# A change to a kernel

A Trainium2 kernel in raw Bass. Each change is traced through the code before it is run; then its result is given, and at the end why.

## The inputs

From the reference program:

~~~python
D_MODEL = 1024
BATCH = 1
SEQ = 256
DEPTH = 2
CHUNK = 64
Q_BLOCK = 128
EPS = 1e-6
A_HEADS = 8
A_HEAD_DIM = 64
A_WIDTH = A_HEADS * A_HEAD_DIM
KV_LATENT = 128
IDX_HEADS = 8
IDX_DIM = 64
TOPK_MAX = 256
B_WIDTH = D_MODEL - A_WIDTH
B_GROUPS = 4
B_GROUP_DIM = B_WIDTH // B_GROUPS
SGU_CHUNK = 128
POOL_WINDOWS = (2, 4, 8, 16)
C_GROUPS = len(POOL_WINDOWS)
C_GROUP_DIM = D_MODEL // C_GROUPS
N_GROUPS = 4
EXPERTS_PER_GROUP = 8
N_EXPERTS = N_GROUPS * EXPERTS_PER_GROUP
TOP_K_IN_GROUP = 2
D_EXPERT = 256
IN_SIZES = (A_WIDTH, KV_LATENT, IDX_HEADS * IDX_DIM, IDX_DIM, IDX_HEADS, B_WIDTH, B_WIDTH)
D_IN = sum(IN_SIZES)
IN_OFFSETS = tuple(int(o) for o in np.cumsum(IN_SIZES)[:-1])
N_EVEN = (DEPTH + 1) // 2
N_ODD = DEPTH // 2
kernel_name = "hybrid_dsa_sgu_pool_hmoe_trunk"
_drawn_inputs = setup_inputs
def setup_inputs(seed: int = 0) -> dict:
    key = jax.random.key(seed)
    ks = iter(jax.random.split(key, 32))
    f32 = jnp.float32
    D = D_MODEL
    def nrm(shape, scale):
        return jax.random.normal(next(ks), shape, f32) * scale
    def gain(shape):
        return 1.0 + 0.02 * jax.random.normal(next(ks), shape, f32)
    return {
        "x": nrm((BATCH, SEQ, D), 1.0),
        "c": nrm((BATCH, D), 1.0),
        "w_mod": nrm((DEPTH, D, 6 * D), 0.5 * D ** -0.5),
        "b_mod": nrm((DEPTH, 6 * D), 0.02),
        "norm_mix": gain((DEPTH, D)),
        "norm_ffn": gain((DEPTH, D)),
        "w_in": nrm((N_EVEN, D, D_IN), D ** -0.5),
        "kv_norm": gain((N_EVEN, KV_LATENT)),
        "w_kv_up": nrm((N_EVEN, KV_LATENT, 2 * A_HEAD_DIM), KV_LATENT ** -0.5),
        "sgu_norm": gain((N_EVEN, B_WIDTH)),
        "w_s": nrm((N_EVEN, B_GROUPS, SGU_CHUNK, SGU_CHUNK), SGU_CHUNK ** -0.5),
        "b_s": gain((N_EVEN, B_GROUPS, SGU_CHUNK)),
        "w_o": nrm((N_EVEN, D, D), D ** -0.5),
        "w_pool": nrm((N_ODD, C_GROUPS, C_GROUP_DIM, C_GROUP_DIM), C_GROUP_DIM ** -0.5),
        "pool_scale": gain((N_ODD, D)),
        "w_gr": nrm((DEPTH, D, N_GROUPS), D ** -0.5),
        "b_gr": nrm((DEPTH, N_GROUPS), 0.01),
        "w_er": nrm((DEPTH, D, N_EXPERTS), D ** -0.5),
        "b_er": nrm((DEPTH, N_EXPERTS), 0.01),
        "w_gate": nrm((DEPTH, N_EXPERTS, D, D_EXPERT), D ** -0.5),
        "w_up": nrm((DEPTH, N_EXPERTS, D, D_EXPERT), D ** -0.5),
        "w_down": nrm((DEPTH, N_EXPERTS, D_EXPERT, D), D_EXPERT ** -0.5),
        "norm_out": gain((D,)),
    }
def setup_inputs(seed=0):
    import zlib
    import numpy as np
    out = dict(_drawn_inputs(seed))
    spreads = {}
    factors = {'norm_mix': 3.066,
     'norm_ffn': 4.151,
     'kv_norm': 8.0,
     'sgu_norm': 8.0,
     'b_s': 7.337,
     'pool_scale': 5.902,
     'b_gr': 5.43,
     'b_er': 6.461,
     'norm_out': 2.812}
    for name, (base, spread) in spreads.items():
        noise = np.random.default_rng([zlib.crc32(name.encode()), seed]).standard_normal(out[name].shape)
        drawn = base * np.exp(spread * noise) if base else spread * noise
        out[name] = __import__('jax').numpy.asarray(drawn.astype(out[name].dtype))
    for name, factor in factors.items():
        out[name] = (out[name] * factor).astype(out[name].dtype)
    return out
~~~

## The kernel

This version passes the check below. Parts that the changes do not touch are left out, as marked.

~~~python
from contextlib import ExitStack
import concourse.bass as bass
from concourse import mybir
F32 = mybir.dt.float32
F32R = mybir.dt.float32r
I32 = mybir.dt.int32
ALU = mybir.AluOpType
ACT = mybir.ActivationFunctionType
AX = mybir.AxisListType.X
P = 128
EPS = 1e-6
CHUNK = 64
# ... lines 13 to 16 left out
def trunk(nc, x, c, w_mod, b_mod, norm_mix, norm_ffn, w_in, kv_norm, w_kv_up, sgu_norm, w_s, b_s, w_o,
          w_pool, pool_scale, w_gr, b_gr, w_er, b_er, w_gate, w_up, w_down, norm_out, out):
    T, D = x.shape[1:]
    L, NE, _, FE = w_gate.shape
# ... lines 21 to 25 left out
    HALF = 512
# ... lines 27 to 35 left out
    with ExitStack() as ctx:
# ... lines 37 to 41 left out
        XS = 4
        ring = sb("ring", [P, CH * KT * HALF])
        dn_w = sb("dn_w", [P, 2, FT, D])
        UT = 2
        UN = KT // UT
        parts = sb("parts", [P, 2, 2, UT, HALF], F32R)
# ... lines 48 to 51 left out
        gates = sb("gates", [P, 4, D])
# ... lines 53 to 55 left out
        before = sb("before", [P, P])
        slot_no = sb("slot_no", [P, SLOTS])
        rows = sb("rows", [9, D])
# ... lines 59 to 83 left out
        def gu_at(s):
            return ring[:, s * KT * HALF:(s + 1) * KT * HALF].rearrange("p (w k f) -> p w k f", w=2, k=KT)
# ... lines 86 to 107 left out
        xn_parts = parts[:].rearrange("p b h k n -> p (b h k n)").rearrange("p (h t d) -> p h t d", h=2, t=TT)
# ... lines 109 to 117 left out
        act_s = hflat[:, 1024:1536].rearrange("p (b t f) -> p b t f", b=2, t=FT)
        actT = hflat[:, 1536:1792].rearrange("p (b t s) -> p b t s", b=2, t=FT)
        PAD = 16
        hp, sA, sB = ar(0, 2176, k=8), ar(2176, 2176, k=8), ar(4352, 2176, k=8)
        wpool = dn_w[:, 0].rearrange("p t d -> p (t d)").rearrange("p (g t n) -> p g t n", g=4, t=2)
        def v3(a, n):
            return rt[:, a:a + TT * n].rearrange("p (t n) -> p t n", t=TT)
        rt_gd, rt_ge, rt_dd, rt_q, rt_m = rt[:, 74:82], rt[:, 82:90], rt[:, 260:262], rt[:, 262:264], rt[:, 110:112]
# ... lines 126 to 134 stand in the diff
        def arrivals(n):
            return 16 * sum(chunk_dmas[i] for i in range(n % CH, n + 1, CH))
# ... lines 137 to 143 stand in the diff
        names = """c_in x_in early_in small_in late_in consts c_tanh csb_ready
            chunk_done acc_dve scaled acc_pool xn_part1 xn_part2 wpool_in mod_kept col_done col_kept ab_ready
            square_sum mean_sq inv_rms xn_ready xT_done hT_act hT_dve x_ready
            ws_turned wsT_copied wsT_ready gain_row gain_ready
            qi_done qi_kept kv_sq kv_ms kv_inv wkv_ready kv_ready kt_turned kiT_ready kvnT_ready
            kup_done kup_kept q_done q_kept v_done v_kept v_poly v_tanh ln_ms ln_inv vln_ready
            u_done u_kept u_poly u_tanh u_ready score_done score_relu score_added
            att_done att_shift att_exp att_ready p_turned pT_ready pv_done cat_act cat_dve
            mix_done sgu_done bT_ready
            lg_done g_shift e_group e_pair_in e_pair asg_ready tot_done tot_ready off_done
            sel_ready comb_ready xg_done xg_act xg_dve win_ready comb_turned combT_ready
            row_done pool_ready y_turned ysl_act ysl_dve out_ready out_stored dve_own pool_own""".split()
        S = {n: sem(n) for n in names}
        chunk_in = [sem(f"chunk_in{i}") for i in range(CH)]
        gu_in = [[sem(f"gu_in{l}_{i}") for i in range(XS)] for l in range(L)]
        dn_in = [[sem(f"dn_in{l}_{i}") for i in range(2)] for l in range(L)]
        E = [{n: sem(f"{n}{l}") for n in ("xw_part1", "xw_ready", "part1_ready", "parts_ready", "unit_done", "part2_kept",
                                          "gu_ready", "gu_tanh", "gl_ready", "act_ready", "act_turned", "actT_ready",
# ... lines 162 to 169 stand in the diff
        def _(sp):
            sp.dma_start(cs[:, 0, :], c.rearrange("b (p k) -> p (b k)", p=P)).then_inc(S["c_in"], 16)
            for t in range(TT):
                sp.dma_start(x_res[:, t, :], x[0, t * P:(t + 1) * P, :]).then_inc(S["x_in"], 16)
            win_in = w_in[0].rearrange("(p k) n -> p k n", k=KT)
            def chunk(n):
                kind, what = plan[n]
                dst, arrived = chunk_at(n), chunk_in[n % CH]
                if kind == "mod":
                    l, v = mods[what // 2]
                    a = v * D + (what % 2) * HALF
                    sp.dma_start(dst, w_mod[l].rearrange("(p k) n -> p k n", k=KT)[:, :, a:a + HALF]).then_inc(arrived, 16)
                elif kind == "out":
                    sp.dma_start(dst, w_o[0].rearrange("(k p) n -> p k n", p=P)[:, :, what * HALF:(what + 1) * HALF]
                                 ).then_inc(arrived, 16)
                elif what == "kv":
                    sp.dma_start(dst[:, :, 0:LAT], win_in[:, :, KV0:KV0 + LAT]).then_inc(arrived, 16)
                    sp.dma_start(dst[:, :, LAT:LAT + 72], win_in[:, :, KI0:KI0 + 72]).then_inc(arrived, 16)
                else:
                    a = {"qi": QI0, "q": Q0, "v": V0, "u": U0}[what]
                    sp.dma_start(dst, win_in[:, :, a:a + HALF]).then_inc(arrived, 16)
            for n in range(FIRST):
# ... lines 192 to 194 left out
            def gate_up(l, s, e):
                for w, src in enumerate((w_gate, w_up)):
                    sp.dma_start(gu_at(s)[:, w], src[l][bass.ds(e, 1)].rearrange("o (p k) f -> p (o k) f", k=KT)
                                 ).then_inc(gu_in[l][s], 16)
            def down(l, b, e):
                sp.dma_start(dn_w[:, b], w_down[l][bass.ds(e, 1)].rearrange("o (p t) d -> p (o t) d", t=FT)
                             ).then_inc(dn_in[l][b], 16)
            def expert_at(j):
                return sp.value_load(eid_i[0:1, bass.ds(j, 1)], min_val=0, max_val=NE - 1)
# ... lines 204 to 210 stand in the diff
                        down(l, j % 2, j - 2)
                sp.wait_ge(S["win_ready"], l + 1)
                groups = sp.value_load(grp_i[0:1, l:l + 1], min_val=0, max_val=(PASSES - 1) * NE // XS) + NE // XS
                with sp.Fori(1, groups) as i:
# ... lines 215 to 221 stand in the diff
                sp.wait_ge(E[l]["down_done"], groups * XS - 3)
                down(l, 0, NE - 2)
                sp.wait_ge(E[l]["down_done"], groups * XS - 2)
                down(l, 1, NE - 1)
                if l == 0:
                    for n in range(FIRST, len(plan)):
                        if n < FIRST + XS:
                            sp.wait_ge(E[l]["parts_ready"], groups * (XS * UN) + UN * (n - FIRST + 1 - XS))
# ... lines 230 to 232 left out
                        if n == FIRST + 1:
# ... lines 234 to 240 left out
        def _(pool):
# ... lines 242 to 256 left out
            for n, (dst, src) in enumerate(((bias_col[:, 0], b_mod[0].rearrange("(v p k) -> p v k", v=6, k=KT)),
# ... lines 258 to 260 left out
                             (rows[0:1], b_mod[0:1, 2 * D:3 * D]), (rows[1:2], b_mod[0:1, 5 * D:6 * D]),
                             (rows[2:3], b_mod[1:2, 2 * D:3 * D]), (rows[3:4], b_mod[1:2, 5 * D:6 * D]),
                             (rows[4:5], pool_scale[0:1]), (rows[5:6], norm_out.rearrange("(o d) -> o d", o=1)),
                             (rows[6:7], norm_mix[1:2]), (rows[7:9], b_mod[1, 0:2 * D].rearrange("(v d) -> v d", v=2)),
# ... lines 265 to 270 left out
                pool.dma_start(dst, src, allow_slow_non_contiguous=True).then_inc(S["early_in" if n < EARLY else "small_in"], 16)
                if n == EARLY - 1:
                    power(0)
            for l in range(L):
                for dst, src in ((wroute[:, l, :, 0:NG], w_gr[l].rearrange("(p k) n -> p k n", k=KT)),
# ... lines 276 to 278 left out
                    pool.dma_start(dst, src).then_inc(S["late_in"], 16)
# ... lines 280 to 297 left out
            def add_up(ms):
                for m in ms:
                    w = chunk_at(chunk_no["mod", m])
                    pool.wait_ge(S["scaled"], BY_POOL.index(m) + 1)
                    done(pool.tensor_tensor(w[:, 0:4, :], w[:, 0:4, :], w[:, 4:8, :], ALU.add))
                    done(pool.tensor_tensor(w[:, 0:2, :], w[:, 0:2, :], w[:, 2:4, :], ALU.add))
                    pool.tensor_tensor(w[:, 0, :], w[:, 0, :], w[:, 1, :], ALU.add).then_inc(S["acc_pool"], 1)
            def split_tokens(l):
                pool.wait_ge(S["xn_part1"], l + 1)
                for t in range(TT):
                    ins = pool.tensor_tensor(xn_parts[:, 1, t], xn[:, t, :], xn_parts[:, 0, t].bitcast(F32), ALU.subtract)
                ins.then_inc(S["xn_part2"], 1)
            def gates_by_slot(l):
                pool.wait_ge(S["sel_ready"], l + 1)
                for t in range(TT):
                    pool.tensor_scalar(comb2[:, t, :], slot_no[:], slot2[:, t:t + 1], gate2[:, t:t + 1], ALU.is_equal, ALU.mult)
                    done(pool.tensor_scalar(comb[:, t, :], slot_no[:], slot1[:, t:t + 1], gate1[:, t:t + 1], ALU.is_equal, ALU.mult))
                    ins = pool.tensor_tensor(comb[:, t, :], comb[:, t, :], comb2[:, t, :], ALU.add)
                ins.then_inc(S["comb_ready"], 1)
# ... lines 317 to 329 stand in the diff
        def _(pe):
            def arrived(key):
                n = chunk_no[key]
                pe.wait_ge(chunk_in[n % CH], arrivals(n))
                return chunk_at(n)
            def turned(src, t, k, natural):
                return src[:, t, k * P:(k + 1) * P] if natural else src[:, t, :].rearrange("p (q k) -> p k q", k=KT)[:, k]
# ... lines 337 to 345 stand in the diff
                    pe.wait_ge(S["pT_ready"], 6)
                wide = vec in GATE
                o = bank[m % 2][:, :] if wide else bank[m % 2][0:1, :]
                if vec in ROW_BIAS:
                    r = ROW_BIAS[vec]
                    pe.matmul(o, row_sel[:, r, :] if wide else ident[0:9, r:r + 1],
                              rows[:, half * HALF:(half + 1) * HALF], start=True, stop=False)
                for k in range(on_pe(m)):
                    pe.matmul(o, csb[:, k, :] if wide else cs[:, 2, k:k + 1], w[:, k, :],
                              start=(k == 0 and vec not in ROW_BIAS), stop=False)
                if m in BY_POOL:
                    pe.wait_ge(S["acc_pool"], BY_POOL.index(m) + 1)
                else:
                    pe.wait_ge(S["acc_dve"], by_dve.index(m) + 1)
                ins = pe.matmul(o, ones[:] if wide else ones[:, 0:1], w[:, 0 if m in BY_POOL else KT - 1, :],
                                start=(on_pe(m) == 0 and vec not in ROW_BIAS), stop=True)
# ... lines 362 to 370 stand in the diff
                waiting = None
                for m in ms:
                    mod_chunk(m)
                    if waiting is not None:
                        column(waiting)
                        waiting = None
                    if m % 2 and mods[m // 2] in columns:
                        waiting = columns.index(mods[m // 2])
                if waiting is not None:
                    column(waiting)
            def turn(n, natural=False):
                pe.wait_ge(S["xn_ready"], n + 1)
                for kk in range(4):
                    for k in (2 * kk, 2 * kk + 1):
                        for t in range(TT):
                            a = (k % 2) * T + t * P
                            ins = pe.transpose(bank[2 + kk][:, a:a + P], turned(xn, t, k, natural), ident[:])
# ... lines 388 to 403 left out
            mod_run(range(0, 4))
            hT_ready(1)
            by_channel(("in", "qi"), (6, 7), S["qi_done"])
            w = arrived(("in", "kv"))
# ... lines 408 to 414 left out
            mod_run(range(4, 6))
# ... lines 416 to 436 left out
            head_units(qiT, kiT, (3, 4, 6), S["score_done"], S["score_relu"])
            for g in range(4):
                ins = pe.transpose(bank[7][:, g * P:(g + 1) * P], ws_raw[:, g, :], ident[:])
            ins.then_inc(S["ws_turned"], 1)
            for k in range(KT):
                ins = pe.matmul(bank[2][:, k:k + 1], rows[:, k * P:(k + 1) * P], ident[0:9, 6:7], start=True, stop=True)
            ins.then_inc(S["gain_row"], 1)
# ... lines 444 to 450 stand in the diff
                for k in range(KT):
# ... lines 452 to 457 stand in the diff
            for t in range(TT):
                ins = pe.matmul(bank[2][:, T + t * P:T + (t + 1) * P], kvnT[:, t * P:(t + 1) * P], wkv[:, 2, :],
                                start=True, stop=True)
            ins.then_inc(S["kup_done"], 1)
            pe.wait_ge(S["score_relu"], 6)
            pe.wait_ge(S["q_kept"], 1)
            by_channel(("in", "u"), (6, 5), S["u_done"])
            mod_run(range(8, 10))
# ... lines 466 to 477 left out
            def turn_p(v):
# ... lines 479 to 482 left out
                for i in range(4):
                    src = att0[:, 4 * v + i, :] if v < 2 else att1[:, 2 * (v - 2) + i % 2, (i // 2) * P:(i // 2 + 1) * P]
                    ins = pe.transpose(b[:, i * P:(i + 1) * P], src, ident[:])
# ... lines 486 to 492 left out
            pe.wait_ge(S["mod_kept"], 10)
# ... lines 494 to 515 left out
            def route(l):
                mod_run((range(10, 12), range(18, 21))[l])
                turn(2 * l + 1)
                if l == 1:
                    mod_run(range(21, 22))
# ... lines 521 to 537 left out
                pe.matmul(b[:, 192:192 + NE], tot[0:NE, :], before[0:NE, 0:NE], start=True, stop=True).then_inc(S["off_done"], 1)
                pe.wait_ge(S["sel_ready"], l + 1)
                pe.wait_ge(S["xn_part2"], l + 1)
                for k in range(KT):
                    if k >= 4:
                        pe.wait_ge(S["xg_dve" if k % 2 else "xg_act"], 4 * l + (k - 4) // 2 + 1)
                    for t in range(TT):
                        for part in range(2):
# ... lines 546 to 552 stand in the diff
                def unit(j, b, u):
                    if u == 0:
                        pe.wait_ge(e["xw_ready"], j + 1)
                        if not isinstance(j, int) or j >= 2:
                            pe.wait_ge(e["gu_ready"], j - 1)
                    pe.wait_ge(e["parts_ready"], j * UN + (u + 1))
                    for i in range(UT):
                        k = UT * u + i
                        for part in range(2):
                            ins = pe.matmul(bank[b % 2][:, :], xw[:, b % 2, k].rearrange("p h s -> p (h s)"), parts[:, u % 2, part, i, :],
# ... lines 563 to 569 left out
                def down(j, b, loaded, quarter):
                    if quarter == 0:
                        pe.wait_ge(dn_in[l][b % 2], loaded)
# ... lines 573 to 583 left out
                def group(i):
                    for b in range(XS):
                        j = i * XS + b
                        last = i * XS + (b - 1), (b - 1) % XS
                        loaded = i * (8 * XS) + 16 * ((b - 1) // 2 + 1)
                        first = isinstance(i, int) and j == 0
                        unit(j, b, 0)
                        unit(j, b, 1)
                        if not first:
                            turn_act(*last)
                        unit(j, b, 2)
                        if not first:
                            down(*last, loaded, 0)
                            down(*last, loaded, 1)
                        unit(j, b, 3)
                        if not first:
                            down(*last, loaded, 2)
# ... lines 601 to 607 stand in the diff
                turn_act(groups * XS - 1, XS - 1)
                for quarter in range(4):
                    down(groups * XS - 1, XS - 1, groups * (8 * XS), quarter)
# ... lines 611 to 617 stand in the diff
                    for t in range(TT):
                        a = (s % 2) * T + t * P
                        ins = pe.transpose(bank[6 + s // 2][:, a:a + P], comb[:, t, s * P:(s + 1) * P], ident[:])
                    if s % 2:
                        ins.then_inc(S["comb_turned"], 1)
                for s in range(4):
                    for half in range(2):
                        if s >= 2:
# ... lines 626 to 642 left out
            mod_run(range(12, 14))
            combine(0)
            mod_run(range(14, 16))
            turn(2, natural=True)
            mod_run(range(16, 18))
# ... lines 648 to 658 left out
            for half in range(2):
                ins = pe.matmul(bank[2 + half][:, :], row_sel[:, 4, :], rows[:, half * HALF:(half + 1) * HALF],
# ... lines 661 to 665 left out
            for half in range(2):
                ins = pe.matmul(bank[2 + half][:, :], row_sel[:, 5, :], rows[:, half * HALF:(half + 1) * HALF],
                                start=True, stop=True)
            ins.then_inc(S["row_done"], 1)
        @block.scalar
        def _(act):
            def mod_run(ms):
                for m in ms:
                    vec, half = mods[m // 2], m % 2
                    act.wait_ge(S["chunk_done"], chunk_no["mod", m] + 1)
                    at = slice(half * HALF, (half + 1) * HALF)
# ... lines 677 to 683 stand in the diff
                            act.copy(raw_col[:, v, :], bank[1][:, 0:KT]).then_inc(S["col_kept"], 1)
            def scale(ms):
                for m in ms:
                    n = chunk_no["mod", m]
                    act.wait_ge(chunk_in[n % CH], arrivals(n))
                    for k in range(KT):
                        w = chunk_at(n)[:, k, :]
                        ins = act.activation(w, w, ACT.Identity, scale=cs[:, 2, k:k + 1])
# ... lines 692 to 709 left out
            mod_run(range(0, 4))
            modulated(0, 0, 0, hT)
            flat = lambda v: v.rearrange("p a b -> p (a b)")
            for i, ready in enumerate((S["qi_done"], None)):
                if ready is not None:
                    act.wait_ge(ready, 1)
                else:
                    act.wait_ge(S["chunk_done"], chunk_no["in", "qi"] + 1)
                act.copy(flat(qiT[:, 2 * i:2 * i + 2, :]), bank[6 + i][:, :]).then_inc(S["qi_kept"], 1)
            act.wait_ge(S["chunk_done"], chunk_no["in", "kv"] + 1)
# ... lines 720 to 722 left out
            mod_run(range(4, 6))
            act.wait_ge(S["early_in"], 16 * EARLY)
            for w in range(2):
                for i in range(2):
                    ins = act.copy(wkv[:, 1 + w, i * HD:(i + 1) * HD], wkv[:, 0, w * HD:(w + 1) * HD])
# ... lines 728 to 731 left out
                    act.wait_ge(S["score_added"], u - 1)
                act.activation(relu[:, u % 2, :], bank[(3, 4, 6)[u % 3]][:, :], ACT.Relu, scale=HD ** -0.5
                               ).then_inc(S["score_relu"], 1)
            act.wait_ge(S["ws_turned"], 1)
            act.copy(flat(wsT), bank[7][:, :]).then_inc(S["wsT_copied"], 1)
            for i, b in enumerate((5, 7)):
                if i == 0:
                    act.wait_ge(S["q_done"], 1)
# ... lines 740 to 746 stand in the diff
                else:
# ... lines 748 to 753 stand in the diff
            act.activation(flat(gtmp), flat(gtmp), ACT.Tanh, scale=GELU_C).then_inc(S["v_tanh"], 1)
            act.wait_ge(S["ws_turned"], 1)
            act.wait_ge(S["score_done"], 6)
            for i, b in enumerate((6, 5)):
                if i == 0:
                    act.wait_ge(S["u_done"], 1)
                else:
                    act.wait_ge(S["chunk_done"], chunk_no["in", "u"] + 1)
                act.copy(flat(uT[:, 2 * i:2 * i + 2, :]), bank[b][:, :])
                act.activation(flat(usq[:, 2 * i:2 * i + 2, :]), bank[b][:, :], ACT.Square).then_inc(S["u_kept"], 1)
            mod_run(range(8, 10))
# ... lines 765 to 773 left out
            def keep_p(v):
# ... lines 775 to 780 left out
                if v < 2:
                    act.copy(pT0[:, v * 512:(v + 1) * 512], b[:, :]).then_inc(S["pT_ready"], 1)
                else:
                    a = 2 * (v - 2) * P
                    act.copy(pT1[:, :, a:a + 2 * P], b[:, :].rearrange("p (s q) -> p s q", s=2)).then_inc(S["pT_ready"], 1)
            def keep_heads(t):
                act.wait_ge(S["pv_done"], 2 * t + 1)
                act.copy(catT[0:HD, 0:4, t * P:(t + 1) * P], bank[3][0:HD, :].rearrange("p (k q) -> p k q", k=4)
# ... lines 789 to 791 left out
            scale((10, 11))
            def route(l):
                mod_run((range(10, 12), range(18, 19))[l])
                squares(2 * l + 1)
                if l == 1:
                    mod_run(range(19, 22))
                modulated(2 * l + 1, l, 2, hT)
# ... lines 799 to 805 stand in the diff
                act.wait_ge(S["e_pair_in"], l + 1)
                act.activation(rt_q, rt_dd, ACT.Exp).then_inc(S["e_pair"], 1)
                for k in range(0, KT, 2):
# ... lines 809 to 815 stand in the diff
                def window(j, b):
                    start = act.value_load(win_i[0:1, bass.ds(j, 1)], min_val=0, max_val=SLOTS)
                    if not isinstance(j, int) or j >= 2:
                        act.wait_ge(e["unit_done"], j * UN - UN)
# ... lines 820 to 829 stand in the diff
                    if not isinstance(j, int) or j >= 2:
                        act.wait_ge(e["gu_ready"], j - 1)
                    act.copy(part2[:, b % 2, :], bank[b % 2][WIN:2 * WIN, :]).then_inc(e["part2_kept"], 1)
                def tanh(j, b):
                    act.wait_ge(e["gu_ready"], j + 1)
                    if not isinstance(j, int) or j >= 2:
                        act.wait_ge(e["act_ready"], j - 1)
                    act.activation(th[:, b % 2, :], gu[:, b % 2, 0:FE], ACT.Tanh, scale=0.5).then_inc(e["gu_tanh"], 1)
                def keep_act(j, b):
# ... lines 839 to 841 left out
                    act.copy(actT[:, b % 2], bank[2 + b % 2][:, 0:FT * P].rearrange("p (t s) -> p t s", t=FT)[:, :, 0:WIN]).then_inc(e["actT_ready"], 1)
                def keep_y(j, b, signal):
# ... lines 844 to 847 left out
                    act.copy(yT[:, 0:4, bass.ds(start, WIN)], bank[4 + 2 * (b % 2)][:, 0:4 * WIN].rearrange("p (k s) -> p k s", k=4)
                             ).then_inc(signal, 1)
                def group(i):
                    for b in range(XS):
                        j, loaded = i * XS + b, i * 32 + 32
# ... lines 853 to 855 left out
                        first_parts(j, b, 0, loaded)
                        if n >= 1:
                            keep_part2(*last)
                        first_parts(j, b, 1, loaded)
                        if n >= 1:
                            tanh(*last)
                        first_parts(j, b, 2, loaded)
                        if n >= 1:
                            keep_act(*last)
                        first_parts(j, b, 3, loaded)
# ... lines 866 to 879 left out
            def combine(l):
                for i in range(2):
                    act.wait_ge(S["comb_turned"], 2 * l + i + 1)
                    act.copy(flat(combT[:, 2 * i:2 * i + 2, :]), bank[6 + i][:, :]).then_inc(S["combT_ready"], 1)
                for s in range(4):
                    act.wait_ge(S["y_turned"], 8 * l + 2 * s + 1)
                    act.copy(ysl[:, s, 0:HALF], bank[2 * (s % 2)][:, :]).then_inc(S["ysl_act"], 1)
            route(0)
            experts(0)
            mod_run(range(12, 14))
# ... lines 890 to 892 left out
            mod_run(range(14, 16))
            modulated(2, 1, 0, hp[:, :, PAD:PAD + T])
            scale((18,))
            mod_run(range(16, 18))
# ... lines 897 to 902 left out
        def _(dve):
# ... lines 904 to 909 left out
            tt, ts, stt = dve.tensor_tensor, dve.tensor_scalar, dve.scalar_tensor_tensor
# ... lines 911 to 918 left out
            def scale_shift(n, l, which):
                sh, sc = (l, which // 2 * 3), (l, which // 2 * 3 + 1)
                dve.wait_ge(S["col_kept"], columns.index(sc) + 1)
                a, s = raw_col[:, columns.index(sc), :], raw_col[:, columns.index(sh), :]
# ... lines 923 to 925 left out
                else:
                    done(tt(ab[:, l, which + 1, :], s, bias_col[:, l, sh[1], :], ALU.add))
                    done(stt(ab[:, l, which, :], a, 1.0, bias_col[:, l, sc[1], :], ALU.add, ALU.add))
                g = {(0, 0): 0, (0, 2): 1, (1, 2): 2, (1, 0): 3}[l, which]
                tt(ab[:, l, which, :], ab[:, l, which, :], gain_col[:, g, :], ALU.mult).then_inc(S["ab_ready"], 1)
# ... lines 931 to 936 left out
            def residual(gate, parts, tmp):
                for n, (t, half, b, ready, value) in enumerate(parts):
                    dve.wait_ge(ready, value)
                    at = slice(half * HALF, (half + 1) * HALF)
                    y = tmp[:, (n % 2) * HALF:(n % 2 + 1) * HALF]
                    done(tt(y, bank[b][:, :], gates[:, gate, at], ALU.mult))
                    ins = tt(x_res[:, t, at], x_res[:, t, at], y, ALU.add)
# ... lines 944 to 947 left out
            def add_up(ms):
                for m in ms:
                    n = chunk_no["mod", m]
                    dve.wait_ge(chunk_in[n % CH], arrivals(n))
                    w = chunk_at(n)
                    done(ts(w[:, KT - 1, :], w[:, KT - 1, :], cs[:, 2, KT - 1:KT], None, ALU.mult))
                    for k in range(on_pe(m), KT - 1):
                        ins = stt(w[:, KT - 1, :], w[:, k, :], cs[:, 2, k:k + 1], w[:, KT - 1, :], ALU.mult, ALU.add)
                        if k < KT - 2:
                            done(ins)
                    ins.then_inc(S["acc_dve"], 1)
# ... lines 959 to 961 left out
            dve.tensor_copy(csb, cs[:, 2, :].unsqueeze(2).to_broadcast([P, KT, P])).then_inc(S["csb_ready"], 1)
            normed(0)
            add_up(range(0, 4))
# ... lines 965 to 967 left out
            add_up(range(4, 6))
            dve.wait_ge(S["kv_sq"], 1)
            ts(stat[:, 8:10], stat[:, 6:8], 1.0 / LAT, EPS, ALU.mult, ALU.add).then_inc(S["kv_ms"], 1)
            for t in range(TT):
                a = t * 200 + LAT
                dve.tensor_copy(kidup[:, t, :].rearrange("p (r d) -> p r d", r=2),
                                bank[2][:, a:a + HD].unsqueeze(1).to_broadcast([P, 2, HD]))
# ... lines 975 to 1000 left out
            def gelu_poly(sq, v, after):
                done(ts(sq, sq, GELU_A, 1.0, ALU.mult, ALU.add))
                tt(sq, sq, v, ALU.mult).then_inc(after, 1)
# ... lines 1004 to 1012 left out
            add_up(range(6, 8))
# ... lines 1014 to 1021 left out
            add_up(range(8, 10))
# ... lines 1023 to 1031 left out
            for t in range(TT):
                ins = ts(vtk[:, t, :], vtk[:, t, :], rt[:, 680 + 2 * t:681 + 2 * t], stat[:, 18 + t:19 + t],
                         ALU.subtract, ALU.mult)
# ... lines 1035 to 1037 left out
            def shift(u):
# ... lines 1039 to 1042 left out
                for i, (h, a) in enumerate(zip(heads, views)):
# ... lines 1044 to 1069 left out
            for g in range(4):
                src = bank[3 + g // 2][:, (g % 2) * T:(g % 2 + 1) * T].rearrange("p (n i) -> p n i", n=2)
                ins = stt(catT[:, 4 + g, :].rearrange("p (n i) -> p n i", n=2), src, sgug[:, g:g + 1],
                          bsb[:, g, :].unsqueeze(1).to_broadcast([P, 2, P]), ALU.mult, ALU.add)
# ... lines 1074 to 1080 left out
            def first_max(oh, src, mx, eq, n):
                done(dve.tensor_reduce(mx, src, AX, ALU.max))
                wide = mx.unsqueeze(2).to_broadcast([P, TT, n])
                done(tt(eq, src, wide, ALU.is_equal))
                done(tt(eq, eq, rank[:, 8 - n:8].unsqueeze(1).to_broadcast([P, TT, n]), ALU.mult))
                done(dve.tensor_reduce(rt_m, eq, AX, ALU.max))
                done(tt(oh, eq, rt_m.unsqueeze(2).to_broadcast([P, TT, n]), ALU.is_equal))
            def route(l):
                if l == 1:
                    add_up((20,))
                normed(2 * l + 1)
                if l == 1:
                    add_up((21,))
# ... lines 1094 to 1098 left out
                for t in range(TT):
                    ins = tt(lg[:, t, :], bank[6][:, t * 64:t * 64 + RCOLS], broute[:, l, :], ALU.add)
# ... lines 1101 to 1103 left out
                tt(v3(74, NG), lg[:, :, 0:NG], gmax.unsqueeze(2).to_broadcast([P, TT, NG]), ALU.subtract).then_inc(S["g_shift"], 1)
                el = rt[:, 112:176].rearrange("p (t g e) -> p t g e", t=TT, g=NG)
                for t in range(TT):
                    ins = tt(el[:, t], lg[:, t, NG:RCOLS].rearrange("p (g e) -> p g e", g=NG),
                             ohg[:, t, :].unsqueeze(2).to_broadcast([P, NG, EG]), ALU.mult)
# ... lines 1109 to 1115 left out
                tt(rt_dd, m2, m1, ALU.subtract).then_inc(S["e_pair_in"], 1)
                for oh, a in ((oh1, asg1), (oh2, asg2)):
                    for t in range(TT):
                        ins = tt(a[:, t].rearrange("p (g e) -> p g e", g=NG), ohg[:, t, :].unsqueeze(2).to_broadcast([P, NG, EG]),
                                 oh[:, t, :].unsqueeze(1).to_broadcast([P, NG, EG]), ALU.mult)
                done(ins)
                tt(asg[:], asg1, asg2, ALU.add).then_inc(S["asg_ready"], 1)
# ... lines 1123 to 1129 left out
                done(tt(g1, pg, rt[:, 264:266], ALU.mult))
                done(tt(g2, g1, rt_q, ALU.mult))
# ... lines 1132 to 1138 left out
                done(tt(pos, bank[7][:, 0:2 * NE].rearrange("p (t e) -> p t e", t=TT),
                        off.unsqueeze(1).to_broadcast([P, TT, NE]), ALU.add))
                slot = [slot1, slot2]
                for n, a in enumerate((asg1, asg2)):
                    done(tt(a, a, pos, ALU.mult))
# ... lines 1144 to 1164 left out
                       ALU.mult, ALU.add).then_inc(S["xg_dve"], 1)
            def experts(l):
                e = E[l]
                def window(j, b):
                    start = dve.value_load(win_i[0:1, bass.ds(j, 1)], min_val=0, max_val=SLOTS)
                    dve.wait_ge(e["xw_part1"], j + 1)
                    tt(xw[:, b % 2, :, 1, :], xgT[:, :, bass.ds(start, WIN)], xw[:, b % 2, :, 0, :].bitcast(F32), ALU.subtract
                       ).then_inc(e["xw_ready"], 1)
# ... lines 1173 to 1179 stand in the diff
                    if not isinstance(j, int) or j >= 2:
                        dve.wait_ge(e["act_ready"], j - 1)
                    tt(gu[:, b % 2, :], bank[b % 2][0:WIN, :], part2[:, b % 2, :], ALU.add).then_inc(e["gu_ready"], 1)
                def silu_mul(j, b):
                    dve.wait_ge(e["gu_tanh"], j + 1)
                    dve.wait_ge(e["gu_ready"], j + 1)
                    g, u = gu[:, b % 2, 0:FE], gu[:, b % 2, FE:2 * FE]
                    stt(gl[:, b % 2, :], th[:, b % 2, :], 1.0, g, ALU.add, ALU.mult).then_inc(e["gl_ready"], 1)
# ... lines 1188 to 1227 left out
            def combine(l):
# ... lines 1229 to 1231 left out
                if l == 0:
                    add_up(range(14, 16))
# ... lines 1234 to 1237 left out
            add_up(range(12, 14))
# ... lines 1239 to 1248 left out
            src, dst = hp, sA
            for g in range(4):
                step, win = 2 ** g, 2 ** (g + 1)
                done(tt(dst[:, 2 * g:KT, PAD:PAD + T], src[:, 2 * g:KT, PAD:PAD + T],
                        src[:, 2 * g:KT, PAD - step:PAD + T - step], ALU.add))
                y, h = dst[:, 2 * g:2 * g + 2, PAD:PAD + T], hp[:, 2 * g:2 * g + 2, PAD:PAD + T]
                done(stt(hT[:, 2 * g:2 * g + 2, win - 1:T], y[:, :, win - 1:T], 1.0 / win, h[:, :, win - 1:T], ALU.mult, ALU.subtract))
                for i in range(2):
                    done(tt(y[:, i, 0:win - 1], y[:, i, 0:win - 1], edge[:, 0:win - 1], ALU.mult))
# ... lines 1258 to 1264 stand in the diff
                ins = tt(gates[:, 2, at], gates[:, 2, at], bank[2 + half][:, :], ALU.mult)
            done(ins)
            residual(2, [(i % 2, i // 2, 4 + i, S["mix_done"], 6 + i + 1) for i in range(4)], ar(8192, 1024))
            route(1)
            experts(1)
            combine(1)
            normed(4, write=False)
            dve.wait_ge(S["row_done"], 2)
            for t in range(TT):
                for half in range(2):
                    at = slice(half * HALF, (half + 1) * HALF)
                    ins = stt(xn[:, t, at], x_res[:, t, at], stat[:, 4 + t:5 + t], bank[2 + half][:, :], ALU.mult, ALU.mult)
# ... lines 1277 to 1279 left out
def kernel(**inputs):
# ... lines 1281 to 1285 left out
    for name in INPUTS:
        a = np.ascontiguousarray(inputs[name])
        arrays[f"in_{name}"] = a
        args.append(nc.dram_tensor(f"in_{name}", a.shape, mybir.dt.from_np(a.dtype), kind="ExternalInput").ap())
    out = nc.dram_tensor("out_0", inputs["x"].shape, F32, kind="ExternalOutput").ap()
# ... lines 1291 to 1293 left out
~~~

## The check

Each version is built for the chip and then run in the instruction-level simulator with its race detector on. The run must end, and the outputs must be finite and agree with the reference within bounds. A version can fail by a data race, a semaphore race, a deadlock, NaN or inf, wrong values, a read of memory that it has not written, or a refusal by the build. The simulator fills memory that was never written with NaN and refuses most reads of bytes that still belong to an earlier tile.

## Change 1, to the kernel above

~~~diff
--- before.py
+++ after.py
@@ -126,9 +126,10 @@
         asg1, asg2, asg, tot = v3(270, NE), v3(334, NE), v3(398, NE), rt[:, 526:526 + P]
         bank = [ctx.enter_context(nc.psum_tensor(f"bank{i}", [P, 512], F32)) for i in range(8)]
         mods = [(l, v) for l in range(L) for v in range(6)]
-        plan = [("mod", m) for m in range(4)] + [("in", "qi"), ("in", "kv"), ("mod", 4), ("mod", 5), ("in", "q"), ("mod", 6),
-                ("mod", 7), ("in", "v"), ("in", "u"), ("mod", 8), ("mod", 9), ("out", 0), ("out", 1)]
-        plan += [("mod", m) for m in range(10, 24)]
+        plan = [("mod", m) for m in range(4)] + [("in", "qi"), ("in", "kv"), ("mod", 4), ("mod", 5), ("in", "q"), ("in", "v"),
+                ("mod", 6), ("mod", 7), ("in", "u"), ("mod", 8), ("mod", 9), ("out", 0), ("out", 1)]
+        plan += [("mod", m) for m in (10, 11, 22, 23, *range(12, 22))]
+        turn_of = {m: i for i, m in enumerate(m for kind, m in plan if kind == "mod")}
         FIRST = plan.index(("mod", 12))
         chunk_no = {key: n for n, key in enumerate(plan)}
         chunk_dmas = [2 if key == ("in", "kv") else 1 for key in plan]
@@ -137,7 +138,9 @@
         GATE = {(0, 2): 0, (0, 5): 1, (1, 2): 2, (1, 5): 3}
         def on_pe(m):
             return 3 if m < 4 or 12 <= m < 16 else 5 if m in (20, 21) else 0
-        BY_POOL = [10, 11, 16, 17, 18, 19, 22, 23]
+        def row_at(m):
+            return gates[0:1, 3, :] if m < 12 else rows[0:1, :]
+        BY_POOL = [10, 11, 22, 23, 16, 17, 18, 19]
         by_dve = [m for m in range(24) if m not in BY_POOL]
         columns = [v for v in mods if v not in GATE]
         ROW_BIAS = {(0, 2): 0, (0, 5): 1, (1, 2): 2, (1, 5): 3, (1, 0): 7, (1, 1): 8}
@@ -162,8 +165,8 @@
                                           "down_done", "y_act", "y_dve", "y_last_act", "y_last_dve")} for l in range(L)]
         def head_at(place):
             return 2 * (place % (H // 2)) + place // (H // 2)
-        def xslot(j):
-            return (FIRST + j) % XS
+        def xslot(l, j):
+            return ((FIRST, len(plan))[l] + j) % XS
         EARLY, SMALL, LATE = 4, 14, 4 * L
         block = ctx.enter_context(nc.Block())
         @block.sync
@@ -204,7 +207,7 @@
             for l in range(L):
                 for j in range(XS):
                     sp.wait_ge(S["chunk_done"], (FIRST, len(plan))[l] - CH + 1 + j)
-                    gate_up(l, xslot(j), j)
+                    gate_up(l, xslot(l, j), j)
                     if l == 1 and j == 2:
                         sp.wait_ge(S["mix_done"], 10)
                     if j >= 2:
@@ -215,7 +218,7 @@
                     for b in range(XS):
                         e = expert_at(i * XS + b)
                         sp.wait_ge(E[l]["parts_ready"], i * (XS * UN) + UN * (b + 1 - XS))
-                        gate_up(l, xslot(b), e)
+                        gate_up(l, xslot(l, b), e)
                         e = expert_at(i * XS + (b - 2))
                         sp.wait_ge(E[l]["down_done"], i * XS + (b - 3))
                         down(l, b % 2, e)
@@ -317,13 +320,13 @@
             add_up((10, 11))
             power(1)
             split_tokens(0)
+            add_up((22, 23))
             gates_by_slot(0)
             add_up((16, 17))
             power(2)
             add_up((18, 19))
             power(3)
             split_tokens(1)
-            add_up((22, 23))
             gates_by_slot(1)
             power(4)
         @block.tensor
@@ -337,9 +340,10 @@
             def mod_chunk(m):
                 vec, half = mods[m // 2], m % 2
                 w = arrived(("mod", m))
-                if m >= 2:
-                    pe.wait_ge(S["mod_kept"], m - 1)
-                    before_it = mods[(m - 2) // 2]
+                i = turn_of[m]
+                if i >= 2:
+                    pe.wait_ge(S["mod_kept"], i - 1)
+                    before_it = next(mods[x // 2] for x in turn_of if turn_of[x] == i - 2)
                     if m % 2 and before_it in columns:
                         pe.wait_ge(S["col_kept"], columns.index(before_it) + 1)
                 if m == 11:
@@ -362,9 +366,9 @@
                 ins.then_inc(S["chunk_done"], 1)
             def column(v):
                 vec = columns[v]
-                pe.wait_ge(S["mod_kept"], 2 * mods.index(vec) + 2)
+                pe.wait_ge(S["mod_kept"], turn_of[2 * mods.index(vec) + 1] + 1)
                 for k in range(KT):
-                    src = turned(gates[0:1, 3:4, :], 0, k, natural=vec in ((1, 0), (1, 1)))
+                    src = turned(row_at(2 * mods.index(vec)).unsqueeze(1), 0, k, natural=vec in ((1, 0), (1, 1)))
                     ins = pe.matmul(bank[1][:, k:k + 1], src, ones[0:1, 0:1], start=True, stop=True)
                 ins.then_inc(S["col_done"], 1)
             def mod_run(ms):
@@ -444,7 +448,6 @@
             pe.wait_ge(S["kvnT_ready"], 1)
             pe.wait_ge(S["wsT_copied"], 1)
             by_channel(("in", "q"), (5, 7), S["q_done"])
-            mod_run(range(6, 8))
             pe.wait_ge(S["score_relu"], 5)
             w = arrived(("in", "v"))
             for t in range(TT):
@@ -452,6 +455,7 @@
                     ins = pe.matmul(bank[3 + t][:, :], hT[:, k, t * P:(t + 1) * P], w[:, k, :],
                                     start=(k == 0), stop=(k == KT - 1))
                 ins.then_inc(S["v_done"] if t == 0 else S["chunk_done"], 1)
+            mod_run(range(6, 8))
             pe.wait_ge(S["gain_ready"], 1)
             pe.wait_ge(S["wkv_ready"], 1)
             pe.matmul(bank[2][:, 0:T], wkv[:, 1, :], kvnT, start=True, stop=True)
@@ -546,7 +550,7 @@
                             ins = pe.matmul(bank[2 + k % 4][:, :], turned(xn_parts[:, part], t, k, False), sel[:, t, :],
                                             start=(t == 0 and part == 0), stop=(t == TT - 1 and part == 1))
                     ins.then_inc(S["xg_done"], 1)
-                if l == 1:
+                if l == 0:
                     mod_run(range(22, 24))
             def experts(l):
                 e = E[l]
@@ -601,7 +605,7 @@
                             down(*last, loaded, 3)
                 pe.wait_ge(S["win_ready"], l + 1)
                 groups = pe.value_load(grp_i[0:1, l:l + 1], min_val=0, max_val=(PASSES - 1) * NE // XS) + NE // XS
-                pe.wait_ge(S["mod_kept"], 12 * (l + 1))
+                pe.wait_ge(S["mod_kept"], (14, 24)[l])
                 group(0)
                 with pe.Fori(1, groups) as i:
                     group(i)
@@ -611,7 +615,7 @@
             def combine(l):
                 pe.wait_ge(E[l]["y_last_act"], 1)
                 pe.wait_ge(E[l]["y_last_dve"], 1)
-                pe.wait_ge(S["mod_kept"], 14 if l == 0 else 24)
+                pe.wait_ge(S["mod_kept"], (16, 24)[l])
                 pe.wait_ge(S["col_kept"], 5 if l == 0 else 8)
                 pe.wait_ge(S["comb_ready"], l + 1)
                 for s in range(4):
@@ -677,7 +681,7 @@
                     if vec in GATE:
                         act.copy(gates[:, GATE[vec], at], bank[m % 2][:, :]).then_inc(S["mod_kept"], 1)
                     else:
-                        act.copy(gates[0:1, 3, at], bank[m % 2][0:1, :]).then_inc(S["mod_kept"], 1)
+                        act.copy(row_at(m)[:, at], bank[m % 2][0:1, :]).then_inc(S["mod_kept"], 1)
                         if half:
                             v = columns.index(vec)
                             act.wait_ge(S["col_done"], v + 1)
@@ -740,7 +744,6 @@
                 else:
                     act.wait_ge(S["chunk_done"], chunk_no["in", "q"] + 1)
                 act.copy(flat(qT[:, 2 * i:2 * i + 2, :]), bank[b][:, :]).then_inc(S["q_kept"], 1)
-            mod_run(range(6, 8))
             for t in range(TT):
                 if t == 0:
                     act.wait_ge(S["v_done"], 1)
@@ -748,6 +751,7 @@
                     act.wait_ge(S["chunk_done"], chunk_no["in", "v"] + 1)
                 act.copy(vtk[:, t, :], bank[3 + t][:, :])
                 act.activation(gtmp[:, t, :], bank[3 + t][:, :], ACT.Square).then_inc(S["v_kept"], 1)
+            mod_run(range(6, 8))
             act.wait_ge(S["kup_done"], 1)
             act.copy(arena[:, 11008:11520], bank[2][:, :]).then_inc(S["kup_kept"], 1)
             act.wait_ge(S["v_poly"], 1)
@@ -799,7 +803,7 @@
                 for t in range(TT):
                     ins = act.copy(xn_parts[:, 0, t], xn[:, t, :])
                 ins.then_inc(S["xn_part1"], 1)
-                if l == 1:
+                if l == 0:
                     scale((22, 23))
                 act.wait_ge(S["g_shift"], l + 1)
                 act.activation(rt_ge, rt_gd, ACT.Exp).then_inc(S["e_group"], 1)
@@ -809,7 +813,7 @@
                     act.wait_ge(S["xg_done"], KT * l + k + 1)
                     act.activation(xgT[:, k, 0:SLOTS], bank[2 + k % 4][:, :], ACT.Identity,
                                    scale=ab[:, l, 2, k:k + 1], bias=ab[:, l, 3, k:k + 1]).then_inc(S["xg_act"], 1)
-                if l == 1:
+                if l == 0:
                     mod_run(range(22, 24))
             def experts(l):
                 e = E[l]
@@ -820,10 +824,10 @@
                     act.copy(xw[:, b % 2, :, 0, :], xgT[:, :, bass.ds(start, WIN)]).then_inc(e["xw_part1"], 1)
                 def first_parts(j, b, u, loaded):
                     if u == 0:
-                        act.wait_ge(gu_in[l][xslot(b)], loaded)
+                        act.wait_ge(gu_in[l][xslot(l, b)], loaded)
                     if not isinstance(j, int) or j * UN + u >= 2:
                         act.wait_ge(e["unit_done"], j * UN + (u - 1))
-                    act.copy(parts[:, u % 2, 0].rearrange("p k (w f) -> p w k f", w=2), gu_at(xslot(b))[:, :, UT * u:UT * u + UT, :]
+                    act.copy(parts[:, u % 2, 0].rearrange("p k (w f) -> p w k f", w=2), gu_at(xslot(l, b))[:, :, UT * u:UT * u + UT, :]
                              ).then_inc(e["part1_ready"], 1)
                 def keep_part2(j, b):
                     act.wait_ge(e["unit_done"], j * UN + UN)
@@ -1173,7 +1177,7 @@
                 def second_parts(j, b, u):
                     dve.wait_ge(e["part1_ready"], j * UN + (u + 1))
                     first, second = (parts[:, u % 2, h].rearrange("p k (w f) -> p w k f", w=2) for h in range(2))
-                    tt(second, gu_at(xslot(b))[:, :, UT * u:UT * u + UT, :], first.bitcast(F32), ALU.subtract
+                    tt(second, gu_at(xslot(l, b))[:, :, UT * u:UT * u + UT, :], first.bitcast(F32), ALU.subtract
                        ).then_inc(e["parts_ready"], 1)
                 def add_parts(j, b):
                     dve.wait_ge(e["part2_kept"], j + 1)
@@ -1258,7 +1262,7 @@
                 tt(hT[:, 2 * g:2 * g + 2, 0:win - 1], y[:, :, 0:win - 1], h[:, :, 0:win - 1], ALU.subtract
                    ).then_inc(S["pool_ready"], 1)
                 src, dst = dst, (sB if g % 2 == 0 else sA)
-            dve.wait_ge(S["mod_kept"], 18)
+            dve.wait_ge(S["mod_kept"], turn_of[17] + 1)
             dve.wait_ge(S["row_done"], 1)
             for half in range(2):
                 at = slice(half * HALF, (half + 1) * HALF)
~~~

### Trace

1. The diff, hunk by hunk.
 - plan: v before mod 6, 7; mod 22, 23 before mod 12; new `turn_of`.
 - `row_at`: row staging in gates[0:1,3] for m<12, in rows[0:1] after; `BY_POOL` reordered.
 - `xslot(l, j)` in sync, scalar and vector code.
 - Pool: `add_up((22, 23))` moved up.
 - `mod_chunk` and `column`: counts by turn.
 - PE and Act: `mod_run(range(6, 8))` after v; 22, 23 in route(0); Act `scale((22, 23))` in route(0).
 - Waits on mod_kept: experts (14, 24), combine (16, 24), vector `turn_of[17] + 1`.

2. Plan numbers. 0-3 mods 0-3, 4 qi, 5 kv, 6-7 mods 4-5, 8 q, 9 v, 10-11 mods 6-7, 12 u, 13-14 mods 8-9, 15-16 out, 17-18 mods 10-11, 19-20 mods 22-23, 21-30 mods 12-21. FIRST goes from 19 to 21 and the length stays 31. Turns: mods 0-11 keep 0-11, 22 is 12, 23 is 13, 12 is 14, 17 is 19, 21 is 23. kv stays at place 5, so `chunk_dmas` still gives it two DMAs.

3. Does each engine consume in plan order, since chunk_done counts it? PE runs q, v, then 6, 7, u, 8, 9; route(0) runs 10, 11, then 22, 23; then 12 on, and 18-21 in route(1). That is the plan. Act waits `chunk_no["mod", m] + 1` and makes its copies in the same order, so mod_kept counts turns.

4. Ring slots. CH is in a left-out line; the wait `- CH + 1 + j` fits xslot only if CH equals XS = 4, as in the passing code. Old FIRST 19 and 31 are both 3 mod 4, which explains the old single formula. Now 21 gives 1 and 31 gives 3.
 For l=0, j=0, the wait is 18, chunk 17 done, slot 17%4 = 1 = xslot(0,0). For j=3 it is 21, chunk 20, slot 0 = xslot(0,3). For l=1, j=0, it is 28, chunk 27, slot 3 = xslot(1,0).
 Afterwards chunk 21+b reuses slot (21+b)%4 under `UN * (n - FIRST + 1 - XS)`, the wait for expert b of the last group. Every printed reader (first_parts, second_parts) passes l.

5. Could the early experts and mod 22, 23 deadlock? Sync wants chunk_done 21 for j=3, that is mod 23 finished. Mod 23 needs acc_pool 4, Pool needs scaled 4, Act's scale needs chunk 20 to arrive, and chunk 20 is in `range(FIRST)`, loaded before the expert part. The slot under it belongs to chunk 16, out 1, finished before route(0). Pool reaches add_up after split_tokens(0), which needs xn_part1; Act signals that immediately before `scale((22, 23))`. No cycle.

6. Counts for Pool: BY_POOL.index gives 10→0, 11→1, 22→2, 23→3, 16→4 to 19→7. Pool order (10,11), (22,23), (16,17), (18,19) agrees. Act's scale of 16, 17 and 19 is in left-out lines; `scale((18,))` prints after experts(0). by_dve keeps the same members in the same order.

7. Banks 0 and 1. m=22, i=12, waits mod_kept 11, so bank 0's copy of m=10 is done. m=23 waits 12, so m=11's copy of bank 1 is done. m=12 waits 13, m=13 waits 14. For odd m, the column reader of bank 1 matters: m=15 (i=17, before it m=13) waits col_kept 5; m=17 waits 6; m=21 waits 7. For m=13 the predecessor is gate chunk 23; the last earlier column, (0,4), was waited for by m=11. Experts use both banks and wait mod_kept 14, which covers 22 and 23. combine(0) uses both too and waits 16, turns 14 and 15 being m=12 and 13; col_kept 5 also holds.

8. Does the early write of gates[:,3] destroy staged rows? Act writes it after chunk_done of m=22; PE's column reads for (0,4) come earlier in its program, and the Trainium skill states that matmuls complete in program order. Later staging goes to rows[0:1]. The final reader of gate 3 is the last residual, behind combine(1), whose PE work waits mod_kept 24.

9. New writer of rows[0:1]: is row 0 still needed? Row 0 holds the bias of (0,2), m=4, 5 only. But `rows[:, half * HALF:...]` reads all nine rows for every row bias, so Act's write could collide with PE's read even though the selector multiplies row 0 by zero.
 - Act's m=12 copy writes columns 0:512 after chunk_done of m=12; m=13 reads 512:1024. Disjoint.
 - m=14 reads 0:512; i=16 waits mod_kept 15, so m=12's copy is done. m=15 reads the other half; waits 16, m=13's copy.
 - Act's m=14 copy overwrites 0:512 after `act.wait_ge(S["col_done"], v + 1)` for (1,0), so column's read is finished.
 - m=16 waits 17 (copy of m=14), m=17 waits 18 (copy of m=15).
 - The pool_scale matmuls follow m=17 and precede m=18 on PE; Act writes m=18 after chunk_done of it.
 - The norm_out matmuls come after experts(1), which waits mod_kept 24.
 Contents are finite, DMA bias or copies, so zero times them stays zero. The gain_row matmuls are long before.

10. Legality of the operands: `row_at(...).unsqueeze(1)` is [1,1,1024]; turned gives [1,128], against ones[0:1,0:1], as before. Act reads PSUM partition 0 and writes SBUF partition 0. Before the column read, both halves are written: the wait is `turn_of[2 * mods.index(vec) + 1] + 1`, for (1,0) 16.

11. Moved mod 6, 7. PE computes v into banks 3 and 4 under the unchanged `pe.wait_ge(S["score_relu"], 5)`, then 6, 7 into banks 0 and 1. Act keeps q, v, then 6, 7, so neither waits on the other's later work. Vector's add_up(6..7) needs chunks 10, 11, whose slots free with mods 4, 5. Nothing before it can need v, since formerly v stood behind mod 7 on PE.
 What did the old order also provide? Act's v copies used to follow acc_dve 8, hence all earlier vector work. Now vtk and gtmp are written without that. Whether these regions alias something still read by vector then lies in left-out lines (86-107, 975-1012); the printed lines show no overlap. This stays open.

12. Remaining waits: vector's pool residual needs m=16, 17, turn_of[17]+1 = 20, correct. PE's `mod_kept` 10 still means m=9. experts(1) wants 24, and m=21 is turn 23.

13. Weighing. Ring slots, semaphore counts, banks and the shared row all agree at every trip run. The riskiest new access is Act's write into rows[0:1], closed by `pe.wait_ge(S["mod_kept"], i - 1)` and the col_done wait; the leftover risk is hidden aliasing around the earlier v copies. A pass is forecast.

Verdict before the run: it passes the check (chance of passing: 77 in 100).

### Result

The version passed the check.

## Why change 1 passed

A near version failed with a data race:

~~~text
RaceCondition: Single-core race (core 0)
WRITE(ring) without proper synchronization with prior op WRITE(ring) that updates chunk_in1 to 144, but this WRITE only waited on chunk_in1 >= 128. Both are SDMA packets (numbered per (queue, engine) ring, over the whole run, in the order their producers registered them): prior is packets on HWDGE queue of SP (qSPDynamicHW) engines 0,1,2,3,4,5,6,7,8,9,10,11,12,13,14,15 (#130 on engine 0); current is packets on HWDGE queue of SP (qSPDynamicHW) engines 0,1,2,3,4,5,6,7,8,9,10,11,12,13,14,15 (#132 on engine 0): same ring (engine 0), but no packet from #130 up to (not including) #132 carries DMB or [cut]
[cut]
~~~

From that version to this one:

~~~diff
--- before.py
+++ after.py
@@ -166,6 +166,6 @@
         def head_at(place):
             return 2 * (place % (H // 2)) + place // (H // 2)
-        def xslot(j):
-            return (FIRST + j) % XS
+        def xslot(l, j):
+            return ((FIRST, len(plan))[l] + j) % XS
         EARLY, SMALL, LATE = 4, 14, 4 * L
         block = ctx.enter_context(nc.Block())
@@ -208,5 +208,5 @@
                 for j in range(XS):
                     sp.wait_ge(S["chunk_done"], (FIRST, len(plan))[l] - CH + 1 + j)
-                    gate_up(l, xslot(j), j)
+                    gate_up(l, xslot(l, j), j)
                     if l == 1 and j == 2:
                         sp.wait_ge(S["mix_done"], 10)
@@ -219,5 +219,5 @@
                         e = expert_at(i * XS + b)
                         sp.wait_ge(E[l]["parts_ready"], i * (XS * UN) + UN * (b + 1 - XS))
-                        gate_up(l, xslot(b), e)
+                        gate_up(l, xslot(l, b), e)
                         e = expert_at(i * XS + (b - 2))
                         sp.wait_ge(E[l]["down_done"], i * XS + (b - 3))
@@ -825,8 +825,8 @@
                 def first_parts(j, b, u, loaded):
                     if u == 0:
-                        act.wait_ge(gu_in[l][xslot(b)], loaded)
+                        act.wait_ge(gu_in[l][xslot(l, b)], loaded)
                     if not isinstance(j, int) or j * UN + u >= 2:
                         act.wait_ge(e["unit_done"], j * UN + (u - 1))
-                    act.copy(parts[:, u % 2, 0].rearrange("p k (w f) -> p w k f", w=2), gu_at(xslot(b))[:, :, UT * u:UT * u + UT, :]
+                    act.copy(parts[:, u % 2, 0].rearrange("p k (w f) -> p w k f", w=2), gu_at(xslot(l, b))[:, :, UT * u:UT * u + UT, :]
                              ).then_inc(e["part1_ready"], 1)
                 def keep_part2(j, b):
@@ -1178,5 +1178,5 @@
                     dve.wait_ge(e["part1_ready"], j * UN + (u + 1))
                     first, second = (parts[:, u % 2, h].rearrange("p k (w f) -> p w k f", w=2) for h in range(2))
-                    tt(second, gu_at(xslot(b))[:, :, UT * u:UT * u + UT, :], first.bitcast(F32), ALU.subtract
+                    tt(second, gu_at(xslot(l, b))[:, :, UT * u:UT * u + UT, :], first.bitcast(F32), ALU.subtract
                        ).then_inc(e["parts_ready"], 1)
                 def add_parts(j, b):
~~~

The easiest place to break was the ring slot for layer 1's first experts. The change moves `FIRST` from 19 to 21 while `len(plan)` stays 31. Before, both were 3 modulo 4, so `(FIRST + j) % XS` served both layers; now they are 1 and 3.

The near version kept that formula. For l=1, j=0, sync waits for `chunk_done` 28, which means chunk 27 (slot 3) is consumed, yet the weights go to slot 1. That slot belongs to chunk 29, mod 20.

The message fits exactly. `chunk_in1` counts chunks 1, 5, 9, 13, 17, 21, 25 and 29, with two DMAs for chunk 5 (`("in", "kv")`). Chunk 25 brings it to 128 and chunk 29 to 144. The prior write is therefore chunk 29's load and the current one very likely `gate_up(1, 1, 0)`, which the wait orders only after chunk 25's arrival. The Trainium skill states the rule: two DMAs on one queue are not ordered without a wait on the first one's completion.

`return ((FIRST, len(plan))[l] + j) % XS` closes it: layer 1 starts in slot 3, which chunk 27 has just freed, and layer 0 in slot 1, which chunk 17 has freed. The Act and vector readers pass the same `l`. The unchanged kernel was protected by 19 and 31 agreeing modulo 4.

The trace in hindsight. The forecast was right. Step 4 decided it, with the right numbers: 18 and chunk 17 in slot 1 for layer 0, 28 and chunk 27 in slot 3 for layer 1, and the reason that the old single formula worked. 

Step 4 inferred that CH, which a left-out line sets, is 4; the message's 128 and 144 agree with that count. Step 13 ranked the `rows[0:1]` staging as riskiest, while the near run shows the ring slot as the fault actually met. Step 6 left the scaling of 16, 17 and 19 unseen, and step 11 left possible aliasing under the earlier v copies open; the pass shows that neither failed in the simulator, nothing about the chip.

To carry over. When a reordered load plan changes a start index that is reduced modulo the ring size, recompute for each phase which slot its wait frees and check that the DMA and every reader use that slot.
